# A change to a kernel

A Trainium2 kernel in Tile. Each change is traced through the code before it is run; then its result is given, and at the end why.

## The inputs

From the reference program:

~~~python
D_MODEL = 1024
BATCH = 1
SEQ = 1024
DEPTH = 1
DEC_BATCH = 8
DEC_SEQ = 4
PAST_LEN = 8192
PAGE_SIZE = 128
N_META = 16
CHUNK = 128
M_HEADS = 4
M_DK = D_MODEL // 8
M_DV = D_MODEL // 4
M_QK = M_HEADS * M_DK
M_V = M_HEADS * M_DV
M_CONV = 4
S_INNER = 2 * D_MODEL
S_HEADDIM = 64
S_HEADS = S_INNER // S_HEADDIM
S_GROUPS = 4
S_STATE = 128
S_CONV = 4
S_XBC = S_INNER + 2 * S_GROUPS * S_STATE
D_FF = 2816
F_CONV = 3
ALPHA = (2 * DEPTH) ** 0.25
BETA = (8 * DEPTH) ** -0.25
LN_EPS = 1e-5
RMS_EPS = 1e-5
IN_SPLITS = (2 * M_QK, M_V, M_V, M_HEADS, M_HEADS, S_INNER, S_XBC, S_HEADS, 2 * D_MODEL)
D_IN = 2 * M_QK + 2 * M_V + 2 * M_HEADS + S_INNER + S_XBC + S_HEADS + 2 * D_MODEL
kernel_name = 'mlstm_ssd_gated_hybrid_step'
_first_inputs = setup_inputs
_narrow_inputs = setup_inputs
~~~

The reference program's inputs, by name, type and shape:

~~~text
x_prompt: float32 [1, 1024, 1024]
x_sample: float32 [8, 4, 1024]
state_mlstm_conv: float32 [1, 8, 3, 1024]
state_mlstm_C: float32 [1, 8, 4, 128, 256]
state_mlstm_n: float32 [1, 8, 4, 128]
state_mlstm_m: float32 [1, 8, 4]
state_ssm_conv: float32 [1, 8, 3, 3072]
state_ssm: float32 [1, 8, 32, 64, 128]
state_ffn_conv: float32 [1, 8, 2, 5632]
meta_tokens: float32 [16, 1024]
ln0_g: float32 [1024]
ln0_b: float32 [1024]
w_in: float32 [1, 1024, 10280]
b_mlstm_if: float32 [1, 8]
w_mlstm_conv: float32 [1, 4, 1024]
b_mlstm_conv: float32 [1, 1024]
mlstm_norm_g: float32 [1, 1024]
w_proj_a: float32 [1, 1024, 1024]
w_ssm_conv: float32 [1, 4, 3072]
b_ssm_conv: float32 [1, 3072]
ssm_dt_bias: float32 [1, 32]
ssm_A_log: float32 [1, 32]
ssm_D: float32 [1, 32]
ssm_norm_g: float32 [1, 2048]
w_proj_b: float32 [1, 2048, 1024]
w_out: float32 [1, 1024, 1024]
ln1_g: float32 [1, 1024]
ln1_b: float32 [1, 1024]
w_up: float32 [1, 1024, 5632]
w_ffn_conv: float32 [1, 3, 5632]
b_ffn_conv: float32 [1, 5632]
w_down: float32 [1, 2816, 1024]
ln2_g: float32 [1, 1024]
ln2_b: float32 [1, 1024]
~~~

## The kernel

This version passes the check below. Parts that the changes do not touch are left out, as marked.

~~~python
from contextlib import ExitStack
import concourse.bass as bass
import concourse.tile as tile
from concourse import mybir
from concourse.masks import make_identity
from concourse._compat import with_exitstack
F32 = mybir.dt.float32
F32R = mybir.dt.float32r
I32 = mybir.dt.int32
AF = mybir.ActivationFunctionType
ALU = mybir.AluOpType
PSUM = bass.MemoryType.PSUM
DRAM = bass.MemoryType.DRAM
NMETA, NS, NB, NI = 16, 32, 8, 4
NA = NMETA + NS
T = 1072
CUT = 14
TC = T - CUT
TF = TC - 2
KD = 8
CHUNKS = [(0, NA)] + [(NA + 128 * c, 128) for c in range(8)]
NT = [(0, 358), (358, 358), (716, 356)]
NTC = [(0, 354), (354, 352), (706, 352)]
NTF = [(0, 352), (352, 352), (704, 352)]
NEG = -1.0e30
ALPHA = 2.0 ** 0.25
# ... lines 27 to 33 stand in the diff
LNPOS = 3
WAHEAD = 150
@with_exitstack
def kernel_body(ctx, tc, I, O):
    nc = tc.nc
    V, S, G, PE = nc.vector, nc.scalar, nc.gpsimd, nc.tensor
    dma = nc.sync.dma_start
    const = ctx.enter_context(tc.tile_pool(name="const", bufs=1))
    wp = ctx.enter_context(tc.tile_pool(name="wp", bufs=2))
# ... lines 43 to 48 stand in the diff
        return pr.tile([128, 512], F32, tag="r", name="rps")
    xd = dr.tile([KD, 128, TC], F32, name="xd")
    vd = dr.tile([T, 1024], F32, name="vd")
    hd = dr.tile([8, 128, TC], F32, name="hd")
# ... lines 53 to 58 stand in the diff
    ebtd = dr.tile([32, T], F32, name="ebtd")
    mdecd = dr.tile([4, 16], F32, name="mdecd")
    sdecd = dr.tile([32, 16], F32, name="sdecd")
    ident = const.tile([128, 128], F32, name="ident")
    make_identity(nc, ident)
    ones = const.tile([128, 128], F32, name="ones")
    V.memset(ones, 1.0)
    def cload(name, shape):
# ... lines 67 to 73 stand in the diff
                    fill=NEG, base=0, channel_multiplier=-1)
    ms = ms.rearrange("p (b i) -> p b i", i=NI)
    G.affine_select(out=ms, in_=ms, pattern=[[-NI, NB], [0, NI]], compare_op=ALU.is_ge,
                    fill=NEG, base=0, channel_multiplier=1)
    mm_ = maskA[:, 0:NMETA]
    G.affine_select(out=mm_, in_=mm_, pattern=[[1, NMETA]], compare_op=ALU.is_ge,
# ... lines 80 to 86 stand in the diff
    G.affine_select(out=bm[0:32], in_=bm[0:32], pattern=[[NI, NB]], compare_op=ALU.is_ge,
# ... lines 88 to 97 stand in the diff
        a = pool.tile(shape, F32, tag="rs_a", name="rs_a")
        h = pool.tile(shape, F32, tag="rs_h", name="rs_h")
        V.tensor_scalar(ti, x.bitcast(I32), 1, None, op0=ALU.logical_shift_right)
        V.tensor_scalar(y, ti, -1.0, float(0x5F3759DF), op0=ALU.mult, op1=ALU.add)
        V.tensor_scalar(h, x, -0.5, None, op0=ALU.mult)
        cur = y.bitcast(F32)
        for _ in range(3):
            if shape[1] == 1:
                V.scalar_tensor_tensor(a, cur, cur, h, op0=ALU.mult, op1=ALU.mult)
            else:
                V.tensor_tensor(a, cur, cur, ALU.mult)
                V.tensor_tensor(a, a, h, ALU.mult)
            V.scalar_tensor_tensor(out, a, 1.5, cur, op0=ALU.add, op1=ALU.mult)
            cur = out
    def split(hi, lo, src):
        S.activation(hi, src, AF.Copy)
        V.tensor_tensor(lo, src, hi.bitcast(F32), ALU.subtract)
    def wload(src, kk=KD, cols=128, pool=wp, tag="w", scale=None, sbufs=None, bufs=None):
        with tc.high_priority(0 if tag == "v" else WAHEAD):
            st = pool.tile([128, kk, cols], F32, tag=tag + "s", name="wst", bufs=sbufs or bufs)
            dma(st, src)
            if scale is not None:
                V.tensor_tensor(st, st, scale[:, :, None].to_broadcast([128, kk, cols]), ALU.mult)
            hi = pool.tile([128, kk, cols], F32R, tag=tag + "h", name="whi", bufs=bufs)
            lo = pool.tile([128, kk, cols], F32R, tag=tag + "l", name="wlo", bufs=bufs)
            split(hi, lo, st)
        return hi, lo
    def mm3(out, ah, al, bh, bl, start, stop):
        PE.matmul(out, ah, bh, start=start, stop=False)
        PE.matmul(out, ah, bl, start=False, stop=False)
        PE.matmul(out, al, bh, start=False, stop=stop)
    def gemm(w, nts, rhs, evac, kk=KD, alloc=gps):
        wh, wl = w
        for j, (t0, n) in enumerate(nts):
            ps = alloc()
            for k in range(kk):
                a, b = rhs(k, t0, n)
                mm3(ps[:, 0:n], wh[:, k, :], wl[:, k, :], a, b, k == 0, k == kk - 1)
            evac(j, t0, n, ps[:, 0:n])
    def gemm_wide(units, nts, rhs, kk=KD):
        ps = [[alloc() for _ in nts] for _, alloc in zip(units, (gps, rps))]
        for k in range(kk):
            for (w, _), pu in zip(units, ps):
                for (t0, n), p in zip(nts, pu):
                    a, b = rhs(k, t0, n)
                    mm3(p[:, 0:n], w[0][:, k, :], w[1][:, k, :], a, b, k == 0, k == kk - 1)
        for (_, evac), pu in zip(units, ps):
            for j, (t0, n) in enumerate(nts):
                evac(j, t0, n, pu[j][:, 0:n])
    def a_cols(pool, src, p=128):
        t = pool.tile([p, NA], F32, tag="acol", name="acol", bufs=3)
        S.copy(t[:, 0:NS], src[:, NMETA:NA])
        S.copy(t[:, NS:NA], src[:, 0:NMETA])
        return t
    def stack3(dst, src, tail):
        a, b = (32, 64) if tail == "lh" else (64, 32)
        S.activation(dst[0:32], src, AF.Copy)
        S.activation(dst[b:b + 32], src, AF.Copy)
        V.tensor_tensor(dst[a:a + 32], src, dst[0:32].bitcast(F32), ALU.subtract)
    def win7(ap):
        return ap[:, 0:56].rearrange("p (b x) -> p b x", x=7)
    def smp(ap):
        return ap.rearrange("p (b i) -> p b i", i=NI)
    xp_cm = tc.tile_pool(name="xp", bufs=1, side="right")
    xp = xp_cm.__enter__()
    xh = xp.tile([128, KD, T], F32R, name="xh")
    xl = xp.tile([128, KD, T], F32R, name="xl")
# ... lines 165 to 168 left out
    def win_load(m):
        return wload(I["win"][m].rearrange("p (k c) -> p k c", c=128))
    with ExitStack() as c0:
        p0 = c0.enter_context(tc.tile_pool(name="p0", bufs=2))
# ... lines 173 to 181 left out
        def norm_in(c, t0, n):
            xt = xts.pop(c)
            st = p0.tile([128, 2, 6], F32, tag="bst", name="bst")
            for j in range(2):
                V.bn_stats(st[:n, j], xt[:n, j * 512:(j + 1) * 512])
            mv = p0.tile([128, 2], F32, tag="mv", name="mv")
            V.bn_aggr(mv[:n], st[:n])
            ve = p0.tile([128, 1], F32, tag="ve", name="ve")
            V.tensor_scalar(ve[:n], mv[:n, 1:2], EPS, None, op0=ALU.add)
            rs = p0.tile([128, 1], F32, tag="rs", name="rs")
            rsqrt(p0, rs[:n], ve[:n], [n, 1])
            V.tensor_scalar(xt[:n], xt[:n], mv[:n, 0:1], rs[:n], op0=ALU.subtract, op1=ALU.mult)
            xf = p0.tile([128, KD, 128], F32, tag="xf", name="xf")
            for q in range(2):
                ps = rps()
                for k in range(4):
                    kk = 4 * q + k
                    PE.transpose(ps[:, k * 128:k * 128 + n], xt[:n, kk * 128:(kk + 1) * 128], ident[:n, :n])
                for k in range(4):
                    kk = 4 * q + k
                    S.activation(xf[:, kk, 0:n], ps[:, k * 128:k * 128 + n], AF.Identity,
                                 scale=ln0[:, kk, 0:1], bias=ln0[:, kk, 1:2])
# ... lines 204 to 206 left out
        def v_tile(half, wv, t0, n):
            ps = gps()
            for k in range(KD):
                a, b = x_rhs(k, t0, n)
                wh, wl = wv[k // 2]
# ... lines 212 to 227 left out
        ln1 = cload("ln1", [128, KD, 2])
# ... lines 229 to 231 left out
        mg = cload("mg", [128, 8])
        sg = cload("sg", [128, 16])
        Dc = cload("Dc", [128, 16])
        V.tensor_scalar(mcw, mcw, 0.5, None, op0=ALU.mult)
        V.tensor_scalar(scw, scw, 0.5, None, op0=ALU.mult)
        V.tensor_scalar(fcw[:, 0:22, :], fcw[:, 0:22, :], 0.5, None, op0=ALU.mult)
        V.tensor_scalar(mg, mg, 0.5, None, op0=ALU.mult)
        def rows(nm, p=96):
# ... lines 240 to 253 left out
        wh, wl = wgt
        for j, (t0, n) in enumerate(NT):
# ... lines 256 to 274 left out
        V.tensor_scalar(A1, A3, cf, None, op0=ALU.mult)
# ... lines 276 to 338 left out
        w_ = A2[64:96]
# ... lines 340 to 345 left out
        for R, tk in ((R1, tk1), (R2, tk2)):
# ... lines 347 to 367 left out
        for c, (t0, n) in enumerate(CHUNKS):
# ... lines 369 to 372 left out
    def run(steps):
        for _ in steps:
            pass
# ... lines 376 to 378 left out
        for j, nt in enumerate(nts):
            gemm(w, [nt], rhs, lambda _, *a, j=j: evac(j, *a))
            yield
    def gate_steps(m):
        w = win_load(M_GT + m)
        def evac(j, t0, n, ps):
            t = evt(n)
            S.activation(t, ps, AF.Tanh, scale=0.5)
            dma(gd[m, :, t0:t0 + n], t)
# ... lines 388 to 391 left out
        si = pool.tile([128, NB, 3], F32, tag="si", name="si", bufs=2)
# ... lines 393 to 395 left out
        def evac(j, t0, n, ps):
            if j == 0:
                S.copy(u[:, 59:75], ps[:, 0:NMETA])
                S.copy(win7(u)[:, :, 3:7], smp(ps[:, NMETA:NA]))
                S.copy(u[:, 75:27 + n], ps[:, NA:n])
            else:
                S.copy(u[:, 27 + t0:27 + t0 + n], ps)
        for j, _ in enumerate(gemm_steps(w, NT, x_rhs, evac)):
            if j < 2:
                yield
        so = pool.tile([128, 27], F32, tag="so", name="so", bufs=2)
# ... lines 407 to 409 left out
        cv = pool.tile([128, 1096], F32, tag="cv", name="cv")
# ... lines 411 to 416 left out
        for d, lo, hi in ((dst[:, 0:NMETA], 56, 72), (dst[:, NA:T], 72, 1096)):
# ... lines 418 to 421 left out
    with ExitStack() as c1:
        mp = c1.enter_context(tc.tile_pool(name="mp", bufs=1))
        def mtile(shape, tag, bufs=1, nm=None):
# ... lines 425 to 437 left out
                to = mtile([128, TC], "to", 2)
                def evac(_, t0, n, ps, to=to):
                    S.activation(to[:, t0:t0 + n], ps, AF.Tanh, scale=0.5)
# ... lines 441 to 443 left out
        def mlstm(h, q, k):
            nm = mtile([128, T], "nm", 2)
# ... lines 446 to 463 left out
            for c, (t0, n) in enumerate(CHUNKS):
# ... lines 465 to 471 left out
                P = mtile([128, 128], "P", 2)
# ... lines 473 to 475 left out
                kw = mtile([128, 128], "kw", 2)
# ... lines 477 to 519 left out
                bst = mtile([128, 6], "bst", 2)
# ... lines 521 to 524 left out
        def mlstm_out(h, hs, mvs, to):
            ve = mtile([128, 9], "ve")
            rs = mtile([128, 9], "rsd")
# ... lines 528 to 534 left out
            for j in range(2):
                for c0_, cn in ((0, 1), (1, 4), (5, 4)):
# ... lines 537 to 541 left out
                    if c0_ == 0:
                        a, lo, hi = to[j][:, 0:NA - CUT], CUT, NA
                    else:
                        s0 = CHUNKS[c0_][0] - CUT
                        a, lo, hi = to[j][:, s0:s0 + 512], 0, 512
# ... lines 547 to 549 left out
        to = o_units(0)
        for h in range(4):
            st = mlstm(h, *qk)
            if h:
                to = o_units(h)
# ... lines 555 to 557 left out
        for _ in range(GATES[0]):
            run(gate_steps(next(gates)))
    with ExitStack() as c2:
        sp = c2.enter_context(tc.tile_pool(name="sp", bufs=1))
        def stile(shape, tag, bufs=1):
# ... lines 563 to 575 left out
        def weave(rec, work, n):
            rec = list(rec)
            done = 0
            for k, step in enumerate(rec):
                step()
                to = n * (k + 1) // len(rec)
                for _ in range(to - done):
                    next(work, None)
                done = to
            run(work)
        def ssd(g, xs, bc):
            st = {}
            def begin(c):
# ... lines 589 to 602 left out
                for i in range(8):
                    S.activation(dec[:n, i, 0:n], dec[:n, i, 0:n], AF.Exp,
                                 bias=tk2[:n, c, g * 8 + i:g * 8 + i + 1], scale=1.0)
# ... lines 606 to 630 left out
                    st["tmp"] = stile([128, 4, NS], "tmps")
# ... lines 632 to 642 left out
                yi = stile([128, 512], "S", 2)
# ... lines 644 to 656 left out
                V.tensor_tensor(st["tmp"][:, :, o:o + 16].rearrange("p m (j i) -> p m j i", i=NI),
                                eps_.rearrange("p (m j x) -> p m j x", j=4, x=32)[:, :, :, 0:NI],
                                E[:, :, NMETA + o:NMETA + o + 16].rearrange("p m (j i) -> p m j i", i=NI), ALU.mult)
# ... lines 660 to 669 left out
            def end(c):
# ... lines 671 to 679 left out
                tmp = stile([128, 4, 128], "tmp")
                if c == 0:
                    V.tensor_copy(tmp[:, :, 0:NMETA], iv[:, :, 0:NMETA])
                    V.tensor_tensor(tmp[:, :, NMETA:n], st["tmp"], iv[:, :, NMETA:n], ALU.add)
# ... lines 684 to 691 left out
                Sn = stile([128, 512], "S", 2)
# ... lines 693 to 707 left out
            for r in range(2):
                yield lambda r=r: sample(r)
                yield lambda r=r: sample_states(r)
            for c in range(9):
                if c < 8:
                    yield lambda c=c: begin(c + 1)
                yield lambda c=c: end(c)
        sums = {}
        def z_steps(g, xs):
            sqa = None
            for i in range(4):
                w = win_load(M_Z + 4 * g + i)
                y = xs[i][:, CUT:T]
                def evac(j, t0, n, ps, y=y):
                    tt = evt(n)
                    S.activation(tt, ps, AF.Tanh, scale=0.5)
                    V.scalar_tensor_tensor(tt, tt, 1.0, ps, op0=ALU.add, op1=ALU.mult)
                    V.tensor_tensor(y[:, t0:t0 + n], y[:, t0:t0 + n], tt, ALU.mult)
                for j, _ in enumerate(gemm_steps(w, NTC, xc_rhs, evac)):
                    if j < 2:
                        yield
                dma(yd[4 * g + i], y)
                sq = stile([128, TC], "u", 2)
                S.activation(sq, y, AF.Square)
                if i:
                    V.tensor_tensor(sq, sq, sqa, ALU.add)
                sqa = sq
                yield
            sums[g] = sqa
        def z_norm(g):
            sqa = sums.pop(g)
            sps = rps()
            V.memset(sps[:, 0:1], 1.0)
            for c, (t0, n) in enumerate(CHUNKS):
                a = max(t0 - CUT, 0)
                n = t0 + n - CUT - a
                PE.matmul(sps[:n, c:c + 1], sqa[:, a:a + n], ones[:, 0:1], start=True, stop=True)
            ve = stile([128, 9], "ve")
            V.tensor_scalar(ve, sps[:, 0:9], 1.0 / 512, 4 * EPS, op0=ALU.mult, op1=ALU.add)
            rs = stile([128, 9], "rsd")
            rsqrt(sp, rs, ve, [128, 9])
            tps = rps()
            PE.transpose(tps[:9, 0:128], rs, ident)
            rt = stile([9, 128], "rt")
            V.tensor_copy(rt, tps[:9, 0:128])
            dma(rd[g:g + 1, 0:NA - CUT], rt[0:1, 0:NA - CUT])
            dma(rd[g:g + 1, NA - CUT:TC].rearrange("o (c t) -> (o c) t", t=128), rt[1:9])
        def work(g, xs, nxt, nbc, n_gates):
            if g:
                yield from z_steps(g - 1, xs)
            for i in range(4):
                if g < 3:
                    for j, _ in enumerate(xs_steps(g + 1, i, nxt)):
                        if j == 1 and g and i == 0:
                            z_norm(g - 1)
                        yield
            if g < 3:
                yield from bc_steps(g + 1, nbc)
            for k in range(n_gates):
                for j, _ in enumerate(gate_steps(next(gates))):
                    if j == 1 and g == 3 and k == 0:
                        z_norm(g - 1)
                    yield
        xs, bc, old = [], [], None
        for i in range(4):
            run(xs_steps(0, i, xs))
        run(bc_steps(0, bc))
        for g in range(4):
            nxt, nbc = [], []
            units = 4 * (g > 0) + 6 * (g < 3) + GATES[1 + g]
            weave(ssd(g, xs, bc), work(g, old, nxt, nbc, GATES[1 + g]), 3 * units)
            old, xs, bc = xs, nxt, nbc
# ... lines 780 to 792 stand in the diff
        if mul is not None:
            V.tensor_tensor(f, f, mul, ALU.mult)
        return pair_of(f)
    def pair_of(f):
        hi, lo = ptile(F32R, "ph"), ptile(F32R, "pl")
        split(hi, lo, f)
        return hi, lo
    def prhs(pairs):
        return lambda k, t0, n: (pairs[k][0][:, t0:t0 + n], pairs[k][1][:, t0:t0 + n])
# ... lines 802 to 1002 stand in the diff
        dma(t, I["ln2"][q:q + 1].rearrange("o e -> (o e)").partition_broadcast(128))
        gb.append(t)
    def norm_stats(t0, n, q, st):
        ps = rps()
        for k in range(4):
            PE.transpose(ps[:n, k * 128:(k + 1) * 128], acc[4 * q + k][:, t0:t0 + n], ident)
# ... lines 1009 to 1024 stand in the diff
            if last and q == 0:
                V.scalar_tensor_tensor(o[:n, h], pss[q][:n], mv[:n, 0:1], gb[0][:n, h], op0=ALU.subtract, op1=ALU.mult)
                V.scalar_tensor_tensor(o[:n, h], o[:n, h], rs[:n], gb[1][:n, h], op0=ALU.mult, op1=ALU.add)
            else:
                S.activation(o[:n, h], pss[q][:n], AF.Identity, scale=rs[:n], bias=nb[:n])
                (V if q or last else G).tensor_tensor(o[:n, h], o[:n, h], gb[0][:n, h], ALU.mult)
                (V if last else G).tensor_tensor(o[:n, h], o[:n, h], gb[1][:n, h], ALU.add)
            if last:
# ... lines 1033 to 1039 stand in the diff
        early.append((st, norm_stats(*(ready + otiles)[0][0:2], 0, st)))
    def norm_next():
        if not early:
            norm_begin()
        st, ps = early.pop()
        t0, n, r0 = ready.pop(0)
        norm_out(t0, n, r0, st, [ps, norm_stats(t0, n, 1, st)], not otiles and len(ready) < 2)
    for nt in NTL:
        for m in range(8):
            hi, lo = ws[m // 2]
            gemm((hi[:, m % 2], lo[:, m % 2]), [nt], prhs(acts), down_evac(m), kk)
            if m % 2 and ready:
# ... lines 1052 to 1058 stand in the diff
_OUTS = {
    "yall": (TF, 1024), "mco": (8, 128, 27), "sco": (24, 128, 27), "fco": (44, 128, 18),
    "pC": (4, 128, 257), "sC": (4, 128, NB * 257), "mo": (4, 9), "pS": (4, 128, 512), "sS": (4, 128, NB * 512),
}
def _inputs(np, d):
    A = {k: np.asarray(v) for k, v in d.items()}
    z = lambda *s: np.zeros(s, np.float32)
    out = {}
    out["xall"] = np.concatenate([A["meta_tokens"], A["x_sample"].reshape(NS, 1024), A["x_prompt"][0]], 0)
    def blocks(w):
        k, m = w.shape
        return w.reshape(k // 128, 128, m // 128, 128).transpose(2, 1, 0, 3).reshape(m // 128, 128, k)
    w = A["w_in"][0]
# ... lines 1072 to 1080 left out
    out["ln1"] = np.stack([cols(A["ln1_g"][0]), cols(A["ln1_b"][0])], 2)
    out["ln2"] = np.stack([A["ln2_g"][0], A["ln2_b"][0]])
    taps = lambda w_, b_: np.stack([cols(r) for r in w_[0]] + [cols(b_[0])], 2)
# ... lines 1084 to 1086 left out
    out["mg"] = cols(A["mlstm_norm_g"][0])
    out["sg"] = cols(A["ssm_norm_g"][0])
    out["Dc"] = cols(np.repeat(A["ssm_D"][0], 64))
    cst = lambda s: s[0].reshape(NB, s.shape[2], -1, 128).transpose(2, 3, 0, 1).reshape(-1, 128, NB * s.shape[2])
# ... lines 1091 to 1094 left out
    out["caug"] = cn.transpose(1, 2, 0, 3).reshape(4, 128, NB * 257)
    out["m0T"] = A["state_mlstm_m"][0].T
    out["s0T"] = A["state_ssm"][0].reshape(NB, 4, 512, 128).transpose(1, 3, 0, 2).reshape(4, 128, NB * 512)
    out["wpa"] = blocks(A["w_proj_a"][0])
    out["wpb"] = blocks(A["w_proj_b"][0]).reshape(8, 128, 2, 1024).transpose(0, 2, 1, 3)
    out["wout"] = blocks(A["w_out"][0])
    out["wup"] = blocks(A["w_up"][0])
    out["wdn"] = blocks(A["w_down"][0])
    return {k: np.ascontiguousarray(v) for k, v in out.items()}
def _outputs(np, r):
    y = r["yall"]
    mco = lambda a: (a[:, :, 0:3].transpose(2, 0, 1).reshape(1, 1, 3, -1),
                     a[:, :, 3:].reshape(-1, 128, NB, 3).transpose(2, 3, 0, 1).reshape(1, NB, 3, -1))
    pm, sm = mco(r["mco"])
# ... lines 1109 to 1111 left out
    sf = f[:, :, 2:].reshape(-1, 128, NB, 2).transpose(2, 3, 0, 1).reshape(1, NB, 2, -1)
    pC = r["pC"]
    sC = r["sC"].reshape(4, 128, NB, 257).transpose(2, 0, 1, 3)
    pS = r["pS"].transpose(0, 2, 1).reshape(1, 1, 32, 64, 128)
    sS = r["sS"].reshape(4, 128, NB, 512).transpose(2, 0, 3, 1).reshape(1, NB, 32, 64, 128)
    res = (y[NS:].reshape(1, 1024, 1024), y[:NS].reshape(NB, NI, 1024),
           pm, pC[None, None, :, :, 0:256], pC[None, None, :, :, 256], r["mo"][:, 8].reshape(1, 1, 4), psc, pS, pf,
           sm, sC[None, ..., 0:256], sC[None, ..., 256], r["mo"][:, 0:8].T[None], ssc, sS, sf)
    return tuple(np.ascontiguousarray(a) for a in res)
def _build(arrays):
    import concourse.bacc as _bacc
    import concourse.tile as _tile
    from concourse import mybir as _mybir
    nc = _bacc.Bacc("TRN2", target_bir_lowering=False, num_devices=1)
    I = {k: nc.dram_tensor(f"in_{k}", a.shape, _mybir.dt.from_np(a.dtype), kind="ExternalInput").ap()
         for k, a in arrays.items()}
    O = {k: nc.dram_tensor(f"out_{k}", s, F32, kind="ExternalOutput").ap() for k, s in _OUTS.items()}
    with _tile.TileContext(nc) as tc:
        kernel_body(tc, I, O)
# ... lines 1131 to 1138 left out
~~~

## The check

Each version is built for the chip and then run in the instruction-level simulator with its race detector on. The run must end, and the outputs must be finite and agree with the reference within bounds. A version can fail by a data race, a semaphore race, a deadlock, NaN or inf, wrong values, a read of memory that it has not written, or a refusal by the build. The simulator fills memory that was never written with NaN and refuses most reads of bytes that still belong to an earlier tile. Tile gives a tile its slot at its first write; tiles of one tag take their slots in the order in which the code first writes them, while other ready work may be reordered; a deadlock over slots is found when the kernel is built. The race detector takes semaphore waits and drains, with what follows from them, as order. Queue order serves between TensorE's matmuls and transposes, except in the row-tile case below; on another engine it does not order a compute instruction's write after an earlier compute instruction's read, whatever the distance. It also counts as data races, when nothing orders them, two engines on one PSUM bank and 32-partition quadrant, reads included; two matmuls from different row tiles of one tiling mode into one bank and quadrant; and two Pool instructions in which different Q7 cores both read or both write the same 16 partitions, the cores being counted from each operand's start partition. A wait on an engine's compute instruction covers its earlier compute instructions. Most reads of SBUF or PSUM bytes last written under another tensor's name are refused, padding included.

## Change 1, to the kernel above

~~~diff
--- before.py
+++ after.py
@@ -27,7 +27,11 @@
 EPS = 1e-5
 QS = 128.0 ** -0.5
 M_QK, M_O, M_Z, M_XS, M_B, M_C, M_GT = 0, 8, 16, 32, 48, 52, 56
-FPARTS = [3, 3, 3, 3, 3, 2, 2, 3]
+HC = 530
+HP = [(0, 266), (266, 264)]
+PLAIN = 2
+AHEAD = 5
+FPARTS = [6, 6, 6, 4]
 NTL = [(0, 352), (352, 352), (704, 352)]
 GATES = (0, 6, 2, 2, 6)
 PW = 1076
@@ -43,6 +47,8 @@
     pg = ctx.enter_context(tc.tile_pool(name="pg", bufs=3, space=PSUM))
     pr = ctx.enter_context(tc.tile_pool(name="pr", bufs=5, space=PSUM))
     dr = ctx.enter_context(tc.tile_pool(name="dr", bufs=1, space=DRAM))
+    rc_cm = tc.tile_pool(name="rc", bufs=1, side="right")
+    rc = rc_cm.__enter__()
     def gps():
         return pg.tile([128, 512], F32, tag="g", name="gps")
     def rps():
@@ -53,6 +59,8 @@
     yd = dr.tile([16, 128, TC], F32, name="yd")
     gd = dr.tile([16, 128, TC], F32, name="gd")
     rd = dr.tile([4, TC], F32, name="rd")
+    x1d = dr.tile([KD, 128, TF], F32, name="x1d")
+    fd = dr.tile([22, 128, TF], F32, name="fd")
     negMd = dr.tile([4, T], F32, name="negMd")
     wind = dr.tile([4, T], F32, name="wind")
     btd = dr.tile([32, T], F32, name="btd")
@@ -67,7 +75,7 @@
         t = const.tile(shape, F32, name="c_" + name)
         dma(t, I[name])
         return t
-    maskA = const.tile([NA, NA], F32, name="maskA")
+    maskA = rc.tile([NA, NA], F32, name="maskA")
     G.memset(maskA, 0.0)
     ms = maskA[:, NMETA:NA]
     G.affine_select(out=ms, in_=ms, pattern=[[1, NS]], compare_op=ALU.is_ge,
@@ -80,7 +88,7 @@
                     fill=NEG, base=NS, channel_multiplier=-1)
     G.affine_select(out=mm_, in_=mm_, pattern=[[0, NMETA]], compare_op=ALU.is_ge,
                     fill=NEG, base=-NS, channel_multiplier=1)
-    bm = const.tile([96, NB], F32, name="bm")
+    bm = rc.tile([96, NB], F32, name="bm")
     G.memset(bm, 1.0)
     G.affine_select(out=bm[0:32], in_=bm[0:32], pattern=[[-NI, NB]], compare_op=ALU.is_ge,
                     fill=0.0, base=0, channel_multiplier=1)
@@ -88,10 +96,10 @@
                     fill=0.0, base=NI - 1, channel_multiplier=-1)
     V.tensor_copy(bm[32:64], bm[0:32])
     V.tensor_copy(bm[64:96], bm[0:32])
-    tk1 = const.tile([128, 9, 12], F32, name="tk1")
-    tk2 = const.tile([128, 9, 96], F32, name="tk2")
-    mdec = const.tile([128, 4, 16], F32, name="mdec")
-    sdec = const.tile([128, 32, 16], F32, name="sdec")
+    tk1 = rc.tile([128, 9, 12], F32, name="tk1")
+    tk2 = rc.tile([128, 9, 96], F32, name="tk2")
+    mdec = rc.tile([128, 4, 16], F32, name="mdec")
+    sdec = rc.tile([128, 32, 16], F32, name="sdec")
     def rsqrt(pool, out, x, shape):
         ti = pool.tile(shape, I32, tag="rs_i", name="rs_i")
         y = pool.tile(shape, I32, tag="rs_y", name="rs_y")
@@ -780,13 +788,13 @@
         run(z_steps(3, old))
         z_norm(3)
     ev.__exit__(None, None, None)
-    pp = ctx.enter_context(tc.tile_pool(name="pp", bufs=1))
+    pa = ctx.enter_context(tc.tile_pool(name="pa", bufs=20))
     evg = tc.tile_pool(name="evg", bufs=3)
     evp = evg.__enter__()
     for m in gates:
         run(gate_steps(m))
-    def ptile(dt, nm, w=TC):
-        return pp.tile([128, PW], dt, tag="P", name=nm, bufs=22)[:, 0:w]
+    def ptile(dt, nm, w=TC, pool=pa):
+        return pool.tile([128, PW], dt, tag="P", name=nm)[:, 0:w]
     def pair(src, mul=None):
         f = ptile(F32, "pf")
         dma(f, src)
@@ -802,201 +810,333 @@
     hp = [pair(hd[k]) for k in range(8)]
     evg.__exit__(None, None, None)
     xp_cm.__exit__(None, None, None)
-    qp_ = ctx.enter_context(tc.tile_pool(name="qmix", bufs=1, side="right"))
-    mix = [qp_.tile([128, TC], F32, name=f"mix{m}") for m in range(8)]
-    with ExitStack() as c3:
-        q2 = c3.enter_context(tc.tile_pool(name="q2", bufs=2, side="right"))
-        def gate_tile(m):
-            t = q2.tile([128, TC], F32, tag="gt", name="gt")
-            dma(t, gd[m])
-            return t
-        def w3(nm, *ix, **kw):
-            src = I[nm]
-            for i in ix:
-                src = src[i]
-            return wload(src.rearrange("p (k c) -> p k c", c=128), **kw)
-        def gemms(unit, rhs):
-            gemm_wide([unit(0), unit(1)], NTC, rhs)
-            for m in range(2, 7):
-                w, evac = unit(m)
-                gemm(w, NTC, rhs, evac, KD, gps if m % 2 else rps)
-            gemm_wide([unit(7)], NTC, rhs)
-        def unit_a(m):
-            w = w3("wpa", m, scale=mg)
-            gt = gate_tile(m)
+    rc_cm.__exit__(None, None, None)
+    pb = ctx.enter_context(tc.tile_pool(name="pb", bufs=20, side="right"))
+    sm = ctx.enter_context(tc.tile_pool(name="sm", bufs=2, side="right"))
+    def btile(dt, nm, w=TC):
+        return ptile(dt, nm, w, pb)
+    mix_ = [btile(F32, "mix", PW) for m in range(8)]
+    mix = [t[:, 0:TC] for t in mix_]
+    def tmp_tile():
+        return sm.tile([128, 354], F32, tag="tmp", name="tmp", bufs=3)
+    def gate_tile(m):
+        t = btile(F32, "gt")
+        dma(t, gd[m])
+        return t
+    def w3(nm, *ix, **kw):
+        src = I[nm]
+        for i in ix:
+            src = src[i]
+        return wload(src.rearrange("p (k c) -> p k c", c=128), **kw)
+    def gemms(unit, rhs):
+        gemm_wide([unit(0), unit(1)], NTC, rhs)
+        for m in range(2, 7):
+            w, evac = unit(m)
+            gemm(w, NTC, rhs, evac, KD, gps if m % 2 else rps)
+        gemm_wide([unit(7)], NTC, rhs)
+    def unit_a(m):
+        w = w3("wpa", m, scale=mg)
+        gt = gate_tile(m)
+        def evac(j, t0, n, ps, gt=gt, m=m):
+            V.scalar_tensor_tensor(mix[m][:, t0:t0 + n], gt[:, t0:t0 + n], 1.0, ps, op0=ALU.add, op1=ALU.mult)
+        return w, evac
+    gemms(unit_a, prhs(hp))
+    for half in range(2):
+        yp = []
+        for k in range(8):
+            if k % 4 == 0:
+                R = btile(F32, "R")
+                gi = half * 2 + k // 4
+                dma(R, rd[gi:gi + 1].rearrange("o t -> (o t)").partition_broadcast(128))
+            yp.append(pair(yd[half * 8 + k], mul=R))
+        def unit_b(m):
+            w = w3("wpb", m, half, scale=sg[:, half * 8:half * 8 + 8])
+            gt = gate_tile(8 + m)
             def evac(j, t0, n, ps, gt=gt, m=m):
-                V.scalar_tensor_tensor(mix[m][:, t0:t0 + n], gt[:, t0:t0 + n], 1.0, ps, op0=ALU.add, op1=ALU.mult)
+                tmp = tmp_tile()
+                V.scalar_tensor_tensor(tmp[:, 0:n], gt[:, t0:t0 + n], 1.0, ps, op0=ALU.add, op1=ALU.mult)
+                V.tensor_tensor(mix[m][:, t0:t0 + n], mix[m][:, t0:t0 + n], tmp[:, 0:n], ALU.add)
             return w, evac
-        gemms(unit_a, prhs(hp))
-        for half in range(2):
-            yp = []
-            for k in range(8):
-                if k % 4 == 0:
-                    R = q2.tile([128, TC], F32, tag="R", name="R")
-                    gi = half * 2 + k // 4
-                    dma(R, rd[gi:gi + 1].rearrange("o t -> (o t)").partition_broadcast(128))
-                yp.append(pair(yd[half * 8 + k], mul=R))
-            def unit_b(m):
-                w = w3("wpb", m, half, scale=sg[:, half * 8:half * 8 + 8])
-                gt = gate_tile(8 + m)
-                def evac(j, t0, n, ps, gt=gt, m=m):
-                    tmp = q2.tile([128, 354], F32, tag="tmp", name="tmp")
-                    V.scalar_tensor_tensor(tmp[:, 0:n], gt[:, t0:t0 + n], 1.0, ps, op0=ALU.add, op1=ALU.mult)
-                    V.tensor_tensor(mix[m][:, t0:t0 + n], mix[m][:, t0:t0 + n], tmp[:, 0:n], ALU.add)
-                return w, evac
-            gemms(unit_b, prhs(yp))
+        gemms(unit_b, prhs(yp))
     mpair = [pair_of(mix[k]) for k in range(8)]
-    x1x = ctx.enter_context(tc.tile_pool(name="x1x", bufs=1, side="right"))
-    def x1tile(k, nm):
-        return ptile(F32R, nm) if k < 3 else x1x.tile([128, TC], F32R, name=f"{nm}{k}")
-    with ExitStack() as c3:
-        q3 = c3.enter_context(tc.tile_pool(name="q3", bufs=2, side="right"))
-        x1p = [(x1tile(k, "x1h"), x1tile(k, "x1l")) for k in range(8)]
-        def unit_out(m, t0, n, s1=None):
-            w = wload(I["wout"][m].rearrange("p (k c) -> p k c", c=128))
-            xr = q3.tile([128, 354], F32, tag="tmp", name="xr")
-            dma(xr[:, 0:n], xd[m, :, t0:t0 + n])
-            def evac(_, t0, n, ps):
-                r = mix[m][:, t0:t0 + n]
-                V.scalar_tensor_tensor(r, ps, 0.5 / ALPHA, xr[:, 0:n], op0=ALU.mult, op1=ALU.add)
+    summed = []
+    def unit_out(m, t0, n, s1=None):
+        w = wload(I["wout"][m].rearrange("p (k c) -> p k c", c=128))
+        xr = tmp_tile()
+        dma(xr[:, 0:n], xd[m, :, t0:t0 + n])
+        def evac(_, t0, n, ps):
+            r = mix[m][:, t0:t0 + n]
+            V.scalar_tensor_tensor(r, ps, 0.5 / ALPHA, xr[:, 0:n], op0=ALU.mult, op1=ALU.add)
+            if m:
+                summed.append(G.tensor_tensor(s1[:, 0:n], mix[0][:, t0:t0 + n] if m == 1 else s1[:, 0:n], r, ALU.add))
+        return w, evac
+    def parts(n):
+        return [(a, min(128, n - a)) for a in range(0, n, 128)]
+    def center(t0, n, s1, summed):
+        mu = rps()
+        PE.matmul(mu[:, 0:n], ones, s1[:, 0:n], start=True, stop=True)
+        vps = None if summed else [rps() for _ in parts(n)]
+        sqa = sm.tile([128, 354], F32, tag="sqa", name="sqa", bufs=1) if summed else None
+        for m in range(8):
+            r = mix[m][:, t0:t0 + n]
+            V.scalar_tensor_tensor(r, mu[:, 0:n], -1.0 / 1024, r, op0=ALU.mult, op1=ALU.add)
+            sq = sqa if summed and m == 0 else tmp_tile()
+            S.activation(sq[:, 0:n], r, AF.Square)
+            if not summed:
+                for (a, w_), vp in zip(parts(n), vps):
+                    PE.matmul(vp[:w_, 0:1], sq[:, a:a + w_], ones[:, 0:1], start=m == 0, stop=m == 7)
+            elif m:
+                G.tensor_tensor(sqa[:, 0:n], sqa[:, 0:n], sq[:, 0:n], ALU.add)
+        return sqa, vps
+    def scale(t0, n, sqa, vps):
+        if sqa is not None:
+            vps = [rps() for _ in parts(n)]
+            for (a, w_), vp in zip(parts(n), vps):
+                PE.matmul(vp[:w_, 0:1], sqa[:, a:a + w_], ones[:, 0:1], start=True, stop=True)
+        ve = sm.tile([128, 3], F32, tag="ve3", name="ve")
+        rs = sm.tile([128, 3], F32, tag="rs3", name="rs")
+        V.memset(ve, 1.0)
+        for q, (a, w_) in enumerate(parts(n)):
+            V.tensor_scalar(ve[:w_, q:q + 1], vps[q][:w_, 0:1], 1.0 / 1024, EPS / ALPHA ** 2,
+                            op0=ALU.mult, op1=ALU.add)
+        rsqrt(sm, rs, ve, [128, 3])
+        rb = rps()
+        for q, (a, w_) in enumerate(parts(n)):
+            dg = sm.tile([128, 128], F32, tag="dg", name="dg")
+            V.tensor_scalar(dg[:w_, 0:w_], ident[:w_, 0:w_], rs[:w_, q:q + 1], None, op0=ALU.mult)
+            PE.matmul(rb[:, a:a + w_], ones[:w_, :], dg[:w_, 0:w_], start=True, stop=True)
+        z = 2 if t0 + n == TC else 0
+        for m in range(8):
+            r = mix[m][:, t0:t0 + n]
+            V.tensor_tensor(r, r, rb[:, 0:n], ALU.mult)
+            S.activation(r, r, AF.Identity, scale=ln1[:, m, 0:1], bias=ln1[:, m, 1:2])
+            split(x1p[m][0][:, t0:t0 + n + z], x1p[m][1][:, t0:t0 + n + z], mix_[m][:, t0:t0 + n + z])
+    x1p = [[(ptile if k < 2 else btile)(F32R, nm, PW) for nm in ("x1h", "x1l")] for k in range(8)]
+    for m in range(8):
+        G.memset(mix_[m][:, TC:2 * HC], 0.0)
+    norm, done = None, None
+    for j, (t0, n) in enumerate(NTC):
+        for m in range(8):
+            if m == 1:
+                s1 = sm.tile([128, 354], F32, tag="s1", name="s1", bufs=1)
+            if j == 0 and m < 2:
                 if m:
-                    G.tensor_tensor(s1[:, 0:n], mix[0][:, t0:t0 + n] if m == 1 else s1[:, 0:n], r, ALU.add)
-            return w, evac
-        def parts(n):
-            return [(a, min(128, n - a)) for a in range(0, n, 128)]
-        def center(t0, n, s1, summed):
-            mu = rps()
-            PE.matmul(mu[:, 0:n], ones, s1[:, 0:n], start=True, stop=True)
-            vps = None if summed else [rps() for _ in parts(n)]
-            sqa = q3.tile([128, 354], F32, tag="sqa", name="sqa", bufs=1) if summed else None
-            for m in range(8):
-                r = mix[m][:, t0:t0 + n]
-                V.scalar_tensor_tensor(r, mu[:, 0:n], -1.0 / 1024, r, op0=ALU.mult, op1=ALU.add)
-                sq = sqa if summed and m == 0 else q3.tile([128, 354], F32, tag="tmp", name="sq")
-                S.activation(sq[:, 0:n], r, AF.Square)
-                if not summed:
-                    for (a, w_), vp in zip(parts(n), vps):
-                        PE.matmul(vp[:w_, 0:1], sq[:, a:a + w_], ones[:, 0:1], start=m == 0, stop=m == 7)
-                elif m:
-                    G.tensor_tensor(sqa[:, 0:n], sqa[:, 0:n], sq[:, 0:n], ALU.add)
-            return sqa, vps
-        def scale(t0, n, sqa, vps):
-            if sqa is not None:
-                vps = [rps() for _ in parts(n)]
-                for (a, w_), vp in zip(parts(n), vps):
-                    PE.matmul(vp[:w_, 0:1], sqa[:, a:a + w_], ones[:, 0:1], start=True, stop=True)
-            ve = q3.tile([128, 3], F32, tag="ve", name="ve")
-            rs = q3.tile([128, 3], F32, tag="rs", name="rs")
-            V.memset(ve, 1.0)
-            for q, (a, w_) in enumerate(parts(n)):
-                V.tensor_scalar(ve[:w_, q:q + 1], vps[q][:w_, 0:1], 1.0 / 1024, EPS / ALPHA ** 2,
-                                op0=ALU.mult, op1=ALU.add)
-            rsqrt(q3, rs, ve, [128, 3])
-            rb = rps()
-            for q, (a, w_) in enumerate(parts(n)):
-                dg = q3.tile([128, 128], F32, tag="dg", name="dg")
-                V.tensor_scalar(dg[:w_, 0:w_], ident[:w_, 0:w_], rs[:w_, q:q + 1], None, op0=ALU.mult)
-                PE.matmul(rb[:, a:a + w_], ones[:w_, :], dg[:w_, 0:w_], start=True, stop=True)
-            for m in range(8):
-                r = mix[m][:, t0:t0 + n]
-                V.tensor_tensor(r, r, rb[:, 0:n], ALU.mult)
-                S.activation(r, r, AF.Identity, scale=ln1[:, m, 0:1], bias=ln1[:, m, 1:2])
-                split(x1p[m][0][:, t0:t0 + n], x1p[m][1][:, t0:t0 + n], r)
-        norm, done = None, None
-        for j, (t0, n) in enumerate(NTC):
-            for m in range(8):
-                if m == 1:
-                    s1 = q3.tile([128, 354], F32, tag="s1", name="s1", bufs=1)
-                if j == 0 and m < 2:
-                    if m:
-                        gemm_wide([unit_out(0, t0, n), unit_out(1, t0, n, s1)], [(t0, n)], prhs(mpair))
-                else:
-                    w, evac = unit_out(m, t0, n, s1 if m else None)
-                    gemm(w, [(t0, n)], prhs(mpair), evac)
-                if m == 0 and norm:
-                    done = (*norm[0:2], *center(*norm, True))
-                if m == LNPOS and done:
-                    scale(*done)
-            norm = (t0, n, s1)
-        scale(*norm[0:2], *center(*norm, False))
-    acc = mix
-    fp = ctx.enter_context(tc.tile_pool(name="fp", bufs=2, side="right"))
+                    gemm_wide([unit_out(0, t0, n), unit_out(1, t0, n, s1)], [(t0, n)], prhs(mpair))
+            else:
+                w, evac = unit_out(m, t0, n, s1 if m else None)
+                gemm(w, [(t0, n)], prhs(mpair), evac)
+            if m == 0 and norm:
+                done = (*norm[0:2], *center(*norm, True))
+            if m == LNPOS and done:
+                scale(*done)
+        norm = (t0, n, s1)
+    scale(*norm[0:2], *center(*norm, False))
+    for m in range(8):
+        dma(x1d[m], mix[m][:, 2:TC])
     def w6(ap):
         return ap[:, 0:48].rearrange("p (b x) -> p b x", x=6)
-    def up_unit(m, tag):
-        w = wload(I["wup"][m].rearrange("p (k c) -> p k c", c=128))
-        u = ptile(F32, "u", 1074)
-        si = fp.tile([128, NB, 2], F32, tag="si", name="si", bufs=2)
+    def put(op, u, t0, n):
+        if t0 == 0:
+            op(u[:, 48:50], 0, 2, None)
+            op(w6(u)[:, :, 2:6], 2, 34, smp)
+            op(u[:, 50:16 + n], 34, n, None)
+        else:
+            op(u[:, 16 + t0:16 + t0 + n], 0, n, None)
+    def put_copy(u, t0, n, ps):
+        put(lambda to, a, b, f: S.copy(to, f(ps[:, a:b]) if f else ps[:, a:b]), u, t0, n)
+    def u_begin(m, u):
+        si = sm.tile([128, NB, 2], F32, tag="si", name="si", bufs=4)
         dma(si, I["fcs"][m].rearrange("p (b r) -> p b r", r=2))
         G.tensor_copy(w6(u)[:, :, 0:2], si)
-        def evac(j, t0, n, ps):
-            if j == 0:
-                S.copy(u[:, 48:50], ps[:, 0:2])
-                S.copy(w6(u)[:, :, 2:6], smp(ps[:, 2:34]))
-                S.copy(u[:, 50:16 + n], ps[:, 34:n])
-            else:
-                S.copy(u[:, 16 + t0:16 + t0 + n], ps)
-        gemm(w, NTC[0:2], prhs(x1p), evac)
-        yield
-        gemm(w, NTC[2:], prhs(x1p), lambda j, *a: evac(2, *a))
-        so = fp.tile([128, 18], F32, tag="so", name="so", bufs=2)
+    raws = [ptile(F32, "raw", PW) for _ in range(4)]
+    ca, cb, ta, sw1, sw2, X, uA, uB = mix_
+    def conv3(m, u, cv):
+        so = sm.tile([128, 18], F32, tag="so", name="so")
         G.tensor_copy(so[:, 0:2], u[:, 1072:1074])
         G.tensor_copy(so[:, 2:18].rearrange("p (b r) -> p b r", r=2), w6(u)[:, :, 4:6])
         dma(O["fco"][m], so)
-        cv = ptile(F32, tag, 1072)
+        cv = cv[:, 0:1072]
         S.activation(cv, u[:, 0:1072], AF.Identity, scale=fcw[:, m, 0:1], bias=fcw[:, m, 3:4])
         for j in range(1, 3):
             V.scalar_tensor_tensor(cv, u[:, j:j + 1072], fcw[:, m, j:j + 1], cv, op0=ALU.mult, op1=ALU.add)
-        yield cv
-    def act_tile(i):
-        ua, ub = up_unit(i, "ca"), up_unit(22 + i, "cb")
-        next(ua)
-        if i == 0:
-            next(ub)
-        ca = next(ua)
-        ta = ptile(F32, "ta", 1072)
-        S.activation(ta, ca, AF.Tanh)
-        V.scalar_tensor_tensor(ca, ta, 1.0, ca, op0=ALU.add, op1=ALU.mult)
-        if i:
-            next(ub)
-        cb = next(ub)
+            yield
+    def act_steps(i, ua, ub):
+        yield from conv3(i, ua, ca)
+        S.activation(ta[:, 0:1072], ca[:, 0:1072], AF.Tanh)
+        V.scalar_tensor_tensor(ca[:, 0:1072], ta[:, 0:1072], 1.0, ca[:, 0:1072], op0=ALU.add, op1=ALU.mult)
+        yield
+        yield from conv3(22 + i, ub, cb)
         f = ta[:, 0:TF]
         V.tensor_tensor(f[:, NS:TF], ca[:, 48:1072], cb[:, 48:1072], ALU.mult)
         V.tensor_tensor(smp(f[:, 0:NS]), w6(ca)[:, :, 0:4], w6(cb)[:, :, 0:4], ALU.mult)
-        hi, lo = ptile(F32R, "ah")[:, 0:TF], ptile(F32R, "al")[:, 0:TF]
+        dma(fd[i], f)
+    def up_w(m):
+        return I["wup"][m].rearrange("p (k c) -> p k c", c=128)
+    def plain(m, u):
+        w = wload(up_w(m))
+        with tc.issue_after(summed[-1].ins):
+            u_begin(m, u)
+        def evac(j, t0, n, ps):
+            put_copy(u, t0, n, ps)
+        gemm(w, NTC[0:2], prhs(x1p), evac)
+        yield
+        gemm(w, NTC[2:], prhs(x1p), evac)
+    plains = [plain(m, u) for m, u in zip((0, 22, 1, 23), raws)]
+    for q in range(3):
+        next(plains[q])
+    for q in range(4):
+        run(plains[q])
+    tf = [[[ptile(F32R, "tf", 2 * HC).rearrange("p (k t) -> p k t", t=HC) for _ in range(2)]
+           for _ in range(2)] for _ in range(3)]
+    for k in range(4):
+        b11, b12 = mix_[k][:, 0:HC], mix_[k][:, HC:2 * HC]
+        b21, b22 = mix_[4 + k][:, 0:HC], mix_[4 + k][:, HC:2 * HC]
+        G.tensor_tensor(b11, b12, b11, ALU.subtract)
+        G.tensor_tensor(b12, b22, b12, ALU.subtract)
+        V.tensor_tensor(b22, b22, b11, ALU.subtract)
+        V.tensor_tensor(b21, b22, b21, ALU.subtract)
+        for f, t in enumerate((b11, b22, b12)):
+            split(tf[f][k // 2][0][:, k % 2], tf[f][k // 2][1][:, k % 2], t)
+    for k in range(4):
+        split(x1p[k][0][:, HC:2 * HC], x1p[k][1][:, HC:2 * HC], mix_[4 + k][:, 0:HC])
+    for i in range(PLAIN):
+        run(act_steps(i, *raws[2 * i:2 * i + 2]))
+    def half(k0, h):
+        return lambda k: [t[:, h * HC:(h + 1) * HC] for t in x1p[k0 + k]]
+    def form(f):
+        return lambda k: [t[:, k % 2] for t in tf[f][k // 2]]
+    PRODUCTS = [("a11", half(0, 0)), ("s1", form(0)), ("s2", form(1)), ("s4", half(4, 1)),
+                ("a12", half(4, 0)), ("s3", form(2)), ("a22", half(0, 1))]
+    loads, forms = {}, {}
+    sums = {nm: (sw1, sw2)[q // 2][:, 512 * (q % 2):512 * (q % 2) + 512].rearrange("p (k c) -> p k c", c=128)
+            for q, nm in enumerate(("s1", "s2", "s4", "s3"))}
+    wf = [wp.tile([128, 2, 4, 128], F32R, tag=t, name="wf") for t in ("ws", "wh", "wl") for _ in range(2)]
+    first = []
+    def up_load(i):
+        loads[i] = []
+        for m in (i, 22 + i):
+            st = raws[2 * (i % 2) + m // 22][:, 0:1024].rearrange("p (k c) -> p k c", c=128)
+            dma(st, up_w(m))
+            loads[i].append(st)
+    def prepare(n):
+        i, p = PLAIN + n // 7, n % 7
+        if i > 21:
+            return
+        if p == 0 and i == PLAIN:
+            up_load(i)
+        if p == 5 and i < 21:
+            up_load(i + 1)
+        ra, rb = loads[i]
+        a11, a12, a21, a22 = ra[:, 0:4], ra[:, 4:8], rb[:, 0:4], rb[:, 4:8]
+        w = wf[n % 6]
+        h, l = forms[n] = w[:, 0], w[:, 1]
+        nm = PRODUCTS[p][0]
+        if nm[0] == "a":
+            split(h, l, {"a11": a11, "a12": a12, "a22": a22}[nm])
+            return
+        t = sums[nm]
+        if nm == "s1":
+            G.tensor_tensor(t, a21, a22, ALU.add)
+        elif nm == "s2":
+            G.tensor_tensor(t, sums["s1"], a11, ALU.subtract)
+        elif nm == "s4":
+            G.tensor_tensor(t, a12, sums["s2"], ALU.subtract)
+        else:
+            G.tensor_tensor(t, a11, a21, ALU.subtract)
+        split(h, l, t)
+    def act_load(i):
+        f = raws[i % 4][:, 0:TF]
+        dma(f, fd[i])
+        t = ptile if i % 2 else btile
+        hi, lo = t(F32R, "ah", TF), t(F32R, "al", TF)
         split(hi, lo, f)
         return hi, lo
+    banks = {}
+    end = iter(())
+    X = X[:, 0:4 * 266].rearrange("p (a t) -> p a t", t=266)
+    for n in range(AHEAD):
+        prepare(n)
+    for i in range(PLAIN, 22):
+        for p, (nm, xf) in enumerate(PRODUCTS):
+            n = 7 * (i - PLAIN) + p
+            prepare(n + AHEAD)
+            wh, wl = forms.pop(n)
+            bank = "acxcaxd"[p]
+            for j, (t0, w_) in enumerate(HP):
+                new = p < 3 or p == 6
+                if new:
+                    banks[bank, j] = (rps if bank in "ac" or (bank, j) == ("x", 0) else gps)()
+                ps = banks[bank, j][:, 0:w_]
+                chk = {} if new else dict(skip_group_check=True)
+                for k in range(4):
+                    xh_, xl_ = xf(k)
+                    a, b = xh_[:, t0:t0 + w_], xl_[:, t0:t0 + w_]
+                    wh_, wl_ = wh[:, k], wl[:, k]
+                    PE.matmul(ps, wh_, a, start=new and k == 0, stop=False, **chk)
+                    PE.matmul(ps, wh_, b, start=False, stop=False, **chk)
+                    PE.matmul(ps, wl_, a, start=False, stop=k == 3, **chk)
+                s1, s5 = X[:, j, 0:w_], X[:, 2 + j, 0:w_]
+                if p == 0:
+                    S.copy(s1, ps)
+                elif p == 1:
+                    S.copy(s5, ps)
+                elif p == 2:
+                    u2 = tmp_tile()[:, 0:w_]
+                    banks["u2", j] = u2
+                    V.tensor_tensor(u2, ps, s1, ALU.add)
+                elif p == 3:
+                    V.tensor_tensor(uA[:, 16 + HC + t0:16 + HC + t0 + w_], ps, banks["u2", j], ALU.add)
+                elif p == 4:
+                    put_copy(uA, t0, w_, ps)
+                elif p == 5:
+                    V.tensor_tensor(s1, ps, s1, ALU.add)
+                    G.tensor_tensor(uB[:, 16 + HC + t0:16 + HC + t0 + w_], s1, s5, ALU.add)
+                else:
+                    put(lambda to, a, b, f: V.tensor_tensor(
+                        to, f(s1[:, a:b]) if f else s1[:, a:b], f(ps[:, a:b]) if f else ps[:, a:b],
+                        ALU.subtract), uB, t0, w_)
+            if p == 2:
+                run(end)
+                u_begin(i, uA)
+                u_begin(22 + i, uB)
+                end = act_steps(i, uA, uB)
+            if p < 2 or p > 3:
+                next(end, None)
+            if i == 21 and p > 1 and p - 2 < FPARTS[0]:
+                first.append(act_load(p - 2))
+    run(end)
+    while len(first) < FPARTS[0]:
+        first.append(act_load(len(first)))
+    acc = [t[:, 0:TF] for t in (mix_[3:] + mix_[0:3])]
+    for m in range(8):
+        dma(acc[m], x1d[m])
     def down_evac(m):
         def evac(j, t0, n, ps):
-            a = acc[m][:, 2 + t0:2 + t0 + n]
+            a = acc[m][:, t0:t0 + n]
             V.scalar_tensor_tensor(a, ps, 1.0 / ALPHA, a, op0=ALU.mult, op1=ALU.add)
         return evac
-    def wdn(m, k0, kk, pool, tag, bufs):
+    def wdn(m, k0, kk, mm):
         with tc.high_priority(WAHEAD):
-            st = wp.tile([128, 2, kk, 128], F32, tag="ws", name="wst")
-            dma(st, I["wdn"][m:m + 2, :, k0 * 128:(k0 + kk) * 128].rearrange("m p (k c) -> p m k c", c=128))
-            hi = pool.tile([128, 2, kk, 128], F32R, tag=tag[0], name="whi", bufs=bufs)
-            lo = pool.tile([128, 2, kk, 128], F32R, tag=tag[1], name="wlo", bufs=bufs)
+            st = wp.tile([128, mm, kk, 128], F32, tag="ws", name="wst")
+            dma(st, I["wdn"][m:m + mm, :, k0 * 128:(k0 + kk) * 128].rearrange("m p (k c) -> p m k c", c=128))
+            pool, th, tl = (wp, "wh", "wl") if m < 4 or mm == 1 else (pa, "P", "P")
+            hi = pool.tile([128, mm, kk, 128], F32R, tag=th, name="whi")
+            lo = pool.tile([128, mm, kk, 128], F32R, tag=tl, name="wlo")
             split(hi, lo, st)
         return hi, lo
-    def down(k0, kk, acts):
-        for m in range(0, 8, 2):
-            hi, lo = wdn(m, k0, kk, wp, ("wh", "wl"), None)
-            for i in range(2):
-                gemm((hi[:, i], lo[:, i]), NTF, prhs(acts), down_evac(m + i), kk, rps)
-    pend = None
     k0 = 0
-    for kk in FPARTS:
-        acts = []
-        for i in range(kk):
-            acts.append(act_tile(k0 + i))
-            if pend and i == (kk - 1 if k0 + kk == 22 else 0):
-                down(*pend)
-        pend = (k0, kk, acts)
+    acts = first
+    for kk, nk in zip(FPARTS, FPARTS[1:]):
+        nxt = []
+        for m in range(8):
+            hi, lo = wdn(m, k0, kk, 1)
+            gemm((hi[:, 0], lo[:, 0]), NTF, prhs(acts), down_evac(m), kk, rps if m % 2 else gps)
+            if m < nk:
+                nxt.append(act_load(k0 + kk + m))
         k0 += kk
-    k0, kk, acts = pend
-    ws = [wdn(m, k0, kk, wp, ("wh", "wl"), None) if m < 4 else wdn(m, k0, kk, pp, ("P", "P"), 22)
-          for m in range(0, 8, 2)]
+        acts = nxt
+    kk = FPARTS[-1]
+    ws = [wdn(m, k0, kk, 2) for m in range(0, 8, 2)]
     gb = []
     for q in range(2):
         t = ptile(F32, "gb", 1024)
@@ -1009,16 +1149,16 @@
         V.bn_stats(st[:n, q], ps[:n])
         return ps
     def norm_st():
-        return fp.tile([128, 2, 6], F32, tag="bst", name="bst")
+        return sm.tile([128, 2, 6], F32, tag="bst", name="bst")
     def norm_out(t0, n, r0, st, pss, last):
         o = ptile(F32, "o", 1024)
-        mv = fp.tile([128, 2], F32, tag="mv", name="mv")
+        mv = sm.tile([128, 2], F32, tag="mv", name="mv")
         V.bn_aggr(mv[:n], st[:n])
-        ve = fp.tile([128, 1], F32, tag="ve", name="ve")
+        ve = sm.tile([128, 1], F32, tag="ve", name="ve")
         V.tensor_scalar(ve[:n], mv[:n, 1:2], EPS / ALPHA ** 2, None, op0=ALU.add)
-        rs = fp.tile([128, 1], F32, tag="rs", name="rs")
-        rsqrt(fp, rs[:n], ve[:n], [n, 1])
-        nb = fp.tile([128, 1], F32, tag="nb", name="nb")
+        rs = sm.tile([128, 1], F32, tag="rs", name="rs")
+        rsqrt(sm, rs[:n], ve[:n], [n, 1])
+        nb = sm.tile([128, 1], F32, tag="nb", name="nb")
         V.tensor_scalar(nb[:n], mv[:n, 0:1], -1.0, rs[:n], op0=ALU.mult, op1=ALU.mult)
         for q in range(2):
             h = slice(q * 512, (q + 1) * 512)
@@ -1033,7 +1173,7 @@
                 dma(O["yall"][r0:r0 + n, h], o[:n, h])
         if not last:
             dma(O["yall"][r0:r0 + n], o[:n])
-    otiles = [(2, NS, 0)] + [(34 + 128 * c, 128, NS + 128 * c) for c in range(8)]
+    otiles = [(0, NS, 0)] + [(NS + 128 * c, 128, NS + 128 * c) for c in range(8)]
     ready, early = [], []
     def norm_begin():
         st = norm_st()
@@ -1052,7 +1192,7 @@
                 norm_next()
             if nt is NTL[-1] and m == 4 and not ready:
                 norm_begin()
-        while otiles and otiles[0][0] + otiles[0][1] <= 2 + nt[0] + nt[1]:
+        while otiles and otiles[0][0] + otiles[0][1] <= nt[0] + nt[1]:
             ready.append(otiles.pop(0))
     while ready:
         norm_next()
~~~

### Trace

1. The diff in order.
- Constants: HC=530, HP, PLAIN, AHEAD, FPARTS=[6,6,6,4].
- New right-side pool `rc` below `xp`; new DRAM tiles `x1d`, `fd`.
- `maskA`, `bm`, `tk1`, `tk2`, `mdec`, `sdec` move from `const` to `rc`.
- `pp` (22 slots) becomes `pa` (20); `pb` (20) and `sm` open on the right after `rc` closes.
- The mix, gate and R tiles go to `pb`; `x1p` is split over `pa` and `pb`.
- The norm writes two pad columns; `x1d` is stored.
- The up projection is rewritten: four `plain` units through `wp` tags ws/wh/wl and PSUM tag g, then seven products per tile.
- Activations spill to `fd`; the down pass is restructured; `otiles` and `acc` shift by two columns.

2. Does anything from `rc` outlive `rc_cm.__exit__`? The tail reads `ident`, `ones`, `ln1`, `fcw`, `mg`, `sg`, all outside `rc`. In the printed lines, the masks and `tk2` belong to phases before it. The right side closes `xp` first, then `rc`, which is stack order. Closed.

3. Is there space? One "P" slot is 1076*4 = 4304 B, padded to 4320; 40 slots give 172800. `wp` has three tags, two slots of 4096 each: 24576. `sm`: tmp 3*1440, sqa 1440, s1 1440, dg 1024, and the small tags (rs_*, ve3, rs3, si, so, bst, mv, ve, rs, nb) about 1016, together 9240. That is 206616. The printed and inferable constants (ident, ones, ln1, fcw, conv taps, gains) come to about 2.7 KB, near 209300. The Trainium skill's SBUF page gives about 208 KiB usable, 212992. Some constants' shapes are left out, but the old tail held 95040 (pp) + 34048 (mix) + 42560 (x1x) + 24576 (wp), plus about 7 KB of q3 scratch and the same constants with some 6.4 KB now in `rc`. That is more than the new total, so the sum fits.

4. Slots in `pa` and `pb` up to the norm. `hp` holds 16 of 20, and each `pair` adds a short-lived f. The `yp` tiles of half 0 take slots that `hp` frees after unit_a's matmuls, which are earlier code. `mpair` is 16, and `x1p` for k<2 adds 4: exactly 20. In `pb`, mix is 8 and `x1p` for k=2..7 is 12: exactly 20, with gate tiles and R already read for the last time. `raws` are first written after all unit_out matmuls in code, so `mpair` can release. No cycle.

5. Pad columns. `G.memset(mix_[m][:, TC:2 * HC], 0.0)` writes columns 1058 and 1059. The last `scale` has t0=706, n=352, z=2, so `split` reads 706:1060 and all of it is written. `half(k0, 1)` later reads 530:1060. No unwritten read.

6. `put` for t0=0, n=354: u columns 48:50 take 0:2, eight windows of four take 2:34, and 50:370 take 34:354, 320 each. With HP, n=266 gives 50:282 for 34:266, 232 each. The second half ends at 16+530+266+264 = 1076, the tile width. The shapes agree.

7. `summed[-1].ins`: the list gains an entry at every m>0 in unit_out. `center` has a parameter of that name, but the evac closes over the outer list. The block's Pool copy is queued behind an earlier add, so there is no backward edge.

8. Weights in the plain units. `plains = [plain(m, u) for m, u in zip((0, 22, 1, 23), raws)]` starts nothing. Then `for q in range(3): next(plains[q])` runs each to its yield: `w = wload(up_w(m))`, `u_begin`, `gemm(w, NTC[0:2], ...)`. The second part, `gemm(w, NTC[2:], prhs(x1p), evac)`, reads the same w after the yield. How many w must be alive together? After three `next` calls: w0 (block 0), w1 (block 22) and w2 (block 1), each with a later reader.

9. How many slots are there? `wp = ...tile_pool(name="wp", bufs=2)`, and `wload` is called without `bufs`, so `whi` (tag "wh") and `wlo` (tag "wl") have two slots each. The unit_out weights have their last readers earlier and release. w0 takes one wh slot and w1 the other. w2's `whi` gets its slot at its first write, `S.activation(hi, src, AF.Copy)` in `split`, so it needs w0 or w1 released.

10. Can w0 be released first by reordering? Its last reader is the matmul group for (706, 352) in `run(plains[0])`. Those matmuls depend on x1p and w0, both ready, so as bare work they could overtake w2's gemm. But their output is `ps = alloc()` with `alloc=gps`: a PSUM tile of tag "g". Tiles of one tag are first written in code order. The order of g tiles from here is: w0 chunks 0 and 1, w1 chunks 0 and 1, w2 chunks 0 and 1, then w0 chunk 2. So w0's chunk 2 tile cannot be first written before w2's chunk 0 tile.

11. Cycle for w2: the first matmul into w2's chunk 0 tile reads `wh[:, 0, :]` of w2, which needs w2's `whi` written, which needs a wh slot, which needs w0's chunk 2 matmuls. Those need a g tile that comes after w2's chunk 0 tile. Releasing w1 instead is no way out: w1's chunk 2 tile is later still. The three g buffers do not matter, because the order blocks and not the count. `tc.high_priority` moves w2's load forward but creates no slot. The cycle stands.

12. Did the old code hold three? `act_tile` ran `next(ua)` and, for i=0, `next(ub)`, then finished `ua`: at most two w. The two wh slots sufficed there, and the count of three is new.

13. Remaining places, briefly. `wf` makes two tiles per tag and reuses n%6 with AHEAD=5, so prepare(n+5) overwrites the form of n-1, whose matmuls are already in code. Bank letters a, x, c, d use fresh tiles at p = 0, 1, 2, 6 and accumulate at 3, 4, 5. Pool operands there (`s1`, `s5`, the weight sums) are SBUF; PSUM is read only by V and S. `wdn` at 2*4*128*4 = 4096 B fits a "P" slot.

14. Forecast: the first fault is the slot cycle at `next(plains[2])`, certain on every schedule because wh slots and g-tile order close it together. It would be found while the kernel is built, before any value is computed. The space sum and pad columns hold in the printed lines.

Verdict before the run: it deadlocks (chance of passing: 4 in 100).

### Result

The version deadlocked.

~~~text
DeadlockException: Deadlock detected!
Tile whi_16109 (needed by I-16111, InstActivation from kernel.py::121) is waiting for a slot of tag 'wh' of pool 'wp' (bufs=2); all of that tag's slots are held by whi_15983, whi_16046.
Tile si_17037 (needed by I-17038, InstDMACopy from kernel.py::949) is waiting for a slot of tag 'si' (without tag= or offset=, a tile's tag is its name) of pool 'sm' (bufs=4); all of that tag's slots are held by si_16551, si_16554, si_16794, si_16797.
If the tiles on a line above must be live at the same time, raise bufs= for their tag or give some of them another tag.
  line 1276, in kernel: nc = _build(arrays)
  line 1269, in _build: with _tile.TileContext(nc) as tc:
~~~

## Trying a fix

Steps 8 to 11 found it: whi_16109 is the third plain unit's weight, and whi_15983 and whi_16046 hold both wh slots. The si_17037 line shows later units stalled behind it. Starting two generators suffices; another wp pair of 8192 B exceeds step 3's spare.

~~~diff
--- before.py
+++ after.py
@@ -983,5 +983,5 @@
         gemm(w, NTC[2:], prhs(x1p), evac)
     plains = [plain(m, u) for m, u in zip((0, 22, 1, 23), raws)]
-    for q in range(3):
+    for q in range(2):
         next(plains[q])
     for q in range(4):
~~~

With two units started, the first finishes before the third loads its weights, so wh and wl each hold two live tiles and the g order no longer closes a cycle. Space is unchanged. Later si tiles should drain with their Pool copies. The remaining risk lies in the seven-product loop and in act_load, which waits in pb for x1p tiles read up to p=4; both recount as sound, so passing is likely. Chance of passing: 84 in 100.

The patched version passed the check.

The pass confirms the slot cycle and that two open generators suffice; the si line of the message went away with no change to `sm`, as the try read it. The patch cures the fault, though the patched version was not run on a chip. It gives up one overlap: the third plain unit's first two chunks no longer precede the first unit's last chunk in the code. No printed line shows another place to mend.

## Why change 1 failed

The stated rule decides it: a tile gets its slot at its first write, and tiles of one tag are first written in code order. A weight whose last reader comes after a `yield` keeps its slot until that reader runs, and the reader here also needs a later PSUM tile. Before the change, `act_tile` had at most two weights open, so `bufs=2` sufficed.

On a chip. The build stops while the instructions are being ordered, so no program exists and nothing reaches a chip.

The trace in hindsight. The forecast before the first run was right. Steps 8 to 11 decided it. Step 3 adds up `sm` wrongly: "about 1016, together 9240". With that step's own 32-byte padding the listed small tags are 256+128+256+192+128+64+192 = 1216, so `sm` is 9440 and the four pools `pa`, `pb`, `wp` and `sm` take 206816, 200 above that step's sum. The patched version builds with the same tiles, which settles the space doubt, including the constants whose shapes are left out. Its pass also bears out the pad columns, the `put` ranges and the `wf` rotation, within the simulator. Step 13 lists the bank letters out of order: by `"acxcaxd"[p]`, c is fresh at p = 1 and x at p = 2.

To carry over. When work is opened ahead, with generators or otherwise, count the tiles that it holds for later readers against the tag's bufs. An excess deadlocks where those readers themselves wait, through the first-write order of another tag or otherwise, for work that needs the tile without a slot.
